# A change to a kernel

A Trainium2 kernel in raw Bass. Each change is traced through the code before it is run; then its result is given, and at the end why.

## The inputs

From the reference program:

~~~python
D_MODEL = 1024
BATCH = 1
SEQ = 1024
DEPTH = 1
CTX_LEN = 256
GRID_W = 64
D_MIX = D_MODEL
W_A = D_MIX // 4
W_B = D_MIX // 4
W_C = D_MIX // 4
W_D = D_MIX - W_A - W_B - W_C
MLSTM_HEADS = 4
MLSTM_HD = W_A // MLSTM_HEADS
MLSTM_CHUNK = 64
SGU_GROUPS = 4
SGU_GD = W_B // SGU_GROUPS
SGU_CHUNK = 128
CONV_WIDTH = 31
CONV_PAD = CONV_WIDTH // 2
S5_P = 16
S5_GROUPS = W_D // S5_P
S5_N = 64
D_FF = -(-8 * D_MODEL // (3 * 256)) * 256
ALPHA = (2 * DEPTH) ** 0.25
BETA = (8 * DEPTH) ** -0.25
LN_EPS = 1e-5
OFF_B = 4 * W_A + 4 * MLSTM_HEADS
OFF_C = OFF_B + 2 * W_B
OFF_D = OFF_C + 2 * W_C
P_IN = OFF_D + W_D
_first_inputs = first_inputs
_narrow_inputs = first_inputs
EPS = 1e-6
CONV_WIDTH_2 = 4
MIX_WIDTH = 2 * D_MODEL
ATT_HEAD_DIM = 64
ATT_WIDTH = MIX_WIDTH // 4
ATT_HEADS = ATT_WIDTH // ATT_HEAD_DIM
Q_BLOCK = 128
SSD_HEAD_DIM = 64
SSD_WIDTH = MIX_WIDTH // 2
SSD_HEADS = SSD_WIDTH // SSD_HEAD_DIM
SSD_GROUPS = 2
SSD_STATE = 128
SSD_CHUNK = 128
DT_MIN = 0.001
def setup_inputs(seed=0):
    out = dict(first_inputs(seed))
    for name, value in second_inputs(seed + 1).items():
        if name != "x":
            out[name + "_2"] = value
    return out
def setup_inputs(seed=0):
    import zlib
    import numpy as np
    out = dict(_drawn_inputs(seed))
    spreads = {}
    factors = {'s5_glu_b': 8.0,
     'norm_g_2': 6.458,
     'q_norm_g_2': 8.0,
     'k_norm_g_2': 8.0,
     'forget_b_2': 8.0,
     'ssd_conv_b_2': 64.0,
     'ssd_dt_bias_2': 2.919,
     'ssd_d_2': 200.0,
     'ssd_norm_g_2': 47.361,
     'lru_conv_b_2': 8.0,
     'lru_w_a_2': 6.585,
     'lru_b_a_2': 200.0,
     'lru_w_x_2': 3.319,
     'lru_b_x_2': 64.0}
    for name, (base, spread) in spreads.items():
        noise = np.random.default_rng([zlib.crc32(name.encode()), seed]).standard_normal(out[name].shape)
        drawn = base * np.exp(spread * noise) if base else spread * noise
        out[name] = jnp.asarray(drawn.astype(out[name].dtype))
    for name, factor in factors.items():
        out[name] = (out[name] * factor).astype(out[name].dtype)
    return out
~~~

## The kernel

This version passes the check below. Parts that the changes do not touch are left out, as marked.

~~~python
import math
from contextlib import ExitStack, contextmanager
import concourse.bass as bass
from concourse import mybir
P = 128
F32 = mybir.dt.float32
ALU = mybir.AluOpType
ACT = mybir.ActivationFunctionType
AX = mybir.AxisListType.X
PSB = 512
D = 1024
KT = D // P
T = 1024
NT = T // P
HALF = 512
# ... lines 16 to 19 left out
O_Q, O_K, O_V, O_O, O_G = 0, W_MIX, 2 * W_MIX, 3 * W_MIX, 4 * W_MIX
O_B = O_G + 4 * HEADS
O_C = O_B + 2 * W_MIX
# ... lines 23 to 35 left out
ATT_W, ATT_H, ATT_HD = 512, 8, 64
SSD_W, SSD_H, SSD_P, SSD_G, SSD_N, SSD_C = 1024, 16, 64, 2, 128, 128
# ... lines 38 to 40 left out
Q_OFF, K_OFF, V_OFF, ZA_OFF = 0, ATT_W, 2 * ATT_W, 3 * ATT_W
# ... lines 42 to 49 left out
MT = MIX_W // P
# ... lines 51 to 60 left out
    def view(self, at, *shape, parts=P):
        n = math.prod(shape)
        assert at + n <= self.size, (at, shape)
        if at < X0:
            assert at + n <= X0
            v = self.t[0:parts, at:at + n]
        else:
            v = self.work[0:parts, at - X0:at - X0 + n]
        if len(shape) == 2:
            v = v.rearrange("p (a b) -> p a b", b=shape[1])
        elif len(shape) == 3:
            v = v.rearrange("p (a b c) -> p a b c", b=shape[1], c=shape[2])
        return v
# ... lines 74 to 87 left out
SIZE = 52800
# ... lines 89 to 117 left out
        free = sorted(nc.released_uncleared_semaphores)
# ... lines 119 to 127 left out
def semaphores(nc, S, ctx, prefix, names):
    n = len(names.split())
    if S.group is None:
        clear_if_used_up(nc, n)
    used_semaphores[0] += n
    return Named({n: ctx.enter_context(nc.semaphore(f"{prefix}_{n}")) for n in names.split()})
# ... lines 134 to 160 left out
def rounded(nc, S, name, at, *shape):
    return nc.alloc_sbuf_tensor_at(name, [P, *shape], FR, offset=S.base + 4 * at)
def psum(nc, ctx, name, *shape):
    return ctx.enter_context(nc.psum_tensor(name, [P, *shape], F32))
def col(S, name, i=0, n=1, parts=slice(0, P)):
    at, _ = COL[name]
# ... lines 167 to 171 left out
        self.nc, self.S, self.chunks, self.ring, self.rows = nc, S, list(range(first, last)), ring, rows
# ... lines 173 to 212 left out
        at, _ = COL["b_mod"]
# ... lines 214 to 220 left out
        A = S.arena
        xtok = A.view(Z0, NT, D)
        ctok = A.view(Z0 + NT * D, NTC, D)
        rows = A.view(Z0 + 10 * D, 3, P)
# ... lines 225 to 324 left out
        self.engine, self.sem, self.n = engine, sem, 0
# ... lines 326 to 341 left out
    A = S.arena
# ... lines 343 to 347 left out
    rows = A.view(C0, N * P)[0:8, :]
    first = A.view(WR0 + 500, 1)[0:8, :]
# ... lines 350 to 476 left out
def stage_mlstm(nc, I, S):
    A = S.arena
# ... lines 479 to 485 left out
    W = A.view(z, 4, 4 * P)
    z += 4 * 4 * P
    sums = A.view(z, NT, 8 * V1)
# ... lines 489 to 497 left out
    part = (slice(0, 64), slice(64, 128))
    order = [NT, NT + 1] + list(range(NT))
    with memory(S) as ctx:
# ... lines 501 to 504 left out
        with block_of(nc, S) as block:
# ... lines 506 to 616 left out
            def _(dve):
# ... lines 618 to 623 left out
                for n in range(NT - 1):
                    for d in range(2):
                        i, to = (n, n + 1) if d == 0 else (NT - 1 - n, NT - 2 - n)
# ... lines 627 to 667 left out
                to = S.htok.rearrange("p i (a e) d -> p i a e d", e=2)
# ... lines 669 to 671 left out
    A = S.arena
# ... lines 673 to 729 left out
    A = S.arena
# ... lines 731 to 737 left out
    V.pw = [A.view(z + i * DT * 9, 9, DT) for i in range(2)]
# ... lines 739 to 744 left out
    V.T = [A.view(SV0, S5G, P), A.view(X0 + V.N_CA, S5G, P)]
# ... lines 746 to 756 left out
def stage_front(nc, I, S):
    V = s5_views(S)
    A = S.arena
    DT, NS = 2 * KT, S5CC + S5C
    w = I["w_in"].rearrange("l (k p) n -> p (l k) n", p=P)
    tiles = [8, 9, 10, 11, 6, 7, 4, 5, 2, 3, 0, 1]
    first = [O_Q, O_Q + P, O_K, O_K + P, O_O, O_O + P, O_B, O_B + P] + [O_C + i * P for i in range(4)]
# ... lines 764 to 772 left out
        jobs.append((lambda k, tok=tok: S.hT[:, k, tok], lambda k: wt[:, k, 272:528], P, 256, "sv", i))
    for i in range(NT):
        tok = slice(i * P, (i + 1) * P)
        jobs.append((lambda k, tok=tok: S.hT[:, k, tok], lambda k: wt[:, k, 0:272], P, 272, "vg", i))
    for i in range(NTC):
        tok = slice(i * P, (i + 1) * P)
        jobs.append((lambda k, tok=tok: S.ctxT[:, k, tok], lambda k: wt[:, k, 0:272], P, 272, "vg", NT + i))
    for j in range(S5L):
        jobs.append((lambda k, j=j: S.hT[:, k, j::S5L], lambda k: wd[:, k, :], P, 256, "s5", j))
    for j in range(S5L):
        jobs.append((lambda k, j=j: S.ctxT[:, k, j::S5L], lambda k: wd[:, k, :], S5CC, 256, "s5c", j))
    for i in range(NTC):
        tok = slice(i * P, (i + 1) * P)
        jobs.append((lambda k, tok=tok: S.ctxT[:, k, tok], lambda k: wk[:, k, :], P, W_MIX, "kc", i))
# ... lines 787 to 789 left out
    at = SV0
    br = [A.view(at + i * 128, KT, S5P) for i in range(2)]
    crow = [A.view(at + 256 + i * P, P) for i in range(2)]
# ... lines 793 to 802 left out
    G, GD = 4, 64
# ... lines 804 to 812 left out
    with memory(S) as ctx:
# ... lines 814 to 822 left out
        cut = [slice(0, HALF), slice(HALF, T)]
        gated_bank = lambda q: pt[:, :] if q == 2 else pa[:, q % 3, :]
        with block_of(nc, S) as block:
# ... lines 826 to 862 left out
            def _(pe):
# ... lines 864 to 873 left out
                def job(n):
                    sta, mov, rows, cols, kind, _ = jobs[n]
# ... lines 876 to 886 left out
                def impulses():
                    pe.wait_ge(p.ca, 1)
                    for d in range(2):
                        for b in range(4):
# ... lines 891 to 893 left out
                            for i in range(4):
                                gr = 8 * (b // 2) + 2 * i + b % 2
                                part, t = slice(64 * (gr % 2), 64 * (gr % 2) + 64), d * KT + gr // 2
# ... lines 897 to 1048 left out
            def _(dve):
                step = Chain(dve, p.dve)
                def rate_powers():
# ... lines 1052 to 1072 left out
                    pw = lambda a, b: tuple(v[:, a:b, :] for v in V.pw)
# ... lines 1074 to 1249 left out
def stage_s5(nc, I, S):
    V = s5_views(S)
    A = S.arena
# ... lines 1253 to 1262 left out
    rows = [A.view(H0 + 6 * T + i * HALF, HALF)[0:2, :] for i in range(2)]
# ... lines 1264 to 1266 left out
    with memory(S) as ctx:
# ... lines 1268 to 1270 left out
        pv = psum(nc, ctx, "s6_v", 2, PSB)
        po = psum(nc, ctx, "s6_o", 2, PSB)
        pm = psum(nc, ctx, "s6_m", PSB)
        pt = psum(nc, ctx, "s6_t", PSB)
        with block_of(nc, S) as block:
# ... lines 1276 to 1290 left out
            def _(pe):
# ... lines 1292 to 1327 left out
                for b in range(4):
                    if b >= 2:
                        pe.wait_ge(s.gelu, b - 1)
                    for i in range(4):
                        g = 8 * (b // 2) + 2 * i + b % 2
                        o = po[:, b % 2, i * P:(i + 1) * P]
                        part = slice(64 * (g % 2), 64 * (g % 2) + 64)
                        pe.matmul(o, V.UT[:, g, S5CC:NS], K[:, g, :], start=True, stop=False)
                        for d in range(2):
                            t = d * KT + g // 2
                            first = S5P if d == 0 else 0
# ... lines 1339 to 1419 left out
    A = S.arena
# ... lines 1421 to 1463 left out
def stage_back(nc, I, S):
    here = lambda name, at, *shape: nc.alloc_sbuf_tensor_at(name, [P, *shape], F32, offset=S.base + 4 * at)
    h_part = S.first_half
    at = X0 + TILE8
# ... lines 1468 to 1480 left out
    gate = here("gate", at + 4 * HALF, 2, HALF)
# ... lines 1482 to 1489 left out
    cut = [slice(0, HALF), slice(HALF, T)]
# ... lines 1491 to 1508 left out
    with ExitStack() as ctx:
# ... lines 1510 to 1514 left out
        po, pn = others[:, 0:2, :], others[:, 2:4, :]
        next_part = SsdProjection(nc, I, S, ctx, pi, others, [w_raw[:, i].rearrange("p k c -> p (k c)") for i in range(2)],
                                  s.lo, s.used, s.hid_lo, sent)
        with nc.Block() as block:
# ... lines 1519 to 1619 left out
            def _(act):
# ... lines 1621 to 1696 left out
                for half in range(2):
                    base = first_of(half)
# ... lines 1699 to 1744 left out
            def _(dve):
# ... lines 1746 to 1853 left out
                for half in range(2):
                    base = first_of(half)
# ... lines 1856 to 1936 left out
FX0 = FD0 + 256
# ... lines 1938 to 1941 left out
        self.part = rounded(nc, S, f"{name}_part", at + 2 * cap, slots, 2, cap)
# ... lines 1943 to 1953 left out
    A = S.arena
# ... lines 1955 to 1959 left out
class SsdProjection:
    QN, N_SC, N, CAP = 256, 12, 20, 1088
    def __init__(self, nc, I, S, ctx, ps, pt, raw, raw_taken, slot_taken, small_free, stored):
        self.nc, self.I, self.S, self.ps, self.pt, self.raw = nc, I, S, ps, pt, raw
        self.raw_taken, self.slot_taken, self.small_free, self.stored = raw_taken, slot_taken, small_free, stored
        A = S.arena
# ... lines 1966 to 1983 left out
    def part(self, n):
# ... lines 1985 to 2029 left out
    def tile(self, pe, n, h):
        s, S, u = self.s, self.S, self.unit(n, h)
# ... lines 2032 to 2034 left out
        part = [self.part_of(n, a, KT, P) for a in range(2)]
# ... lines 2036 to 2043 left out
        s, S, ps, pt = self.s, self.S, self.ps, self.pt
# ... lines 2045 to 2138 left out
        nc, S, s, V = self.nc, self.S, self.s, self.V
        taps = lambda m, k: col(S, "ssd_conv_w_2", 12 * k + m)
        step = Chain(dve, s.dve)
# ... lines 2142 to 2176 left out
def stage_lru(nc, I, S):
    A = S.arena
    w = I["w_in_2"].rearrange("l (k p) n -> p (l k) n", p=P)
    xc, r, g, m2 = (A.view(Z0 + i * 4 * T, 4, T) for i in range(4))
    W = Pieces(nc, S, "lj", Z0 + 16 * T, 4, T)
# ... lines 2182 to 2188 left out
    with memory(S) as ctx:
# ... lines 2190 to 2194 left out
        with block_of(nc, S) as block:
# ... lines 2196 to 2212 left out
            def _(pe):
                def tile(n):
                    pe.wait_ge(s.lo, n + 1)
                    part = [W.part_of(n, a, KT, P) for a in range(2)]
# ... lines 2217 to 2228 left out
                for n in range(16):
                    gate, m, h = n // 8, (n // 2) % 4, n % 2
# ... lines 2231 to 2239 left out
            def _(act):
# ... lines 2241 to 2268 left out
                for n in range(16):
                    gate, m, h = n // 8, (n // 2) % 4, n % 2
                    act.wait_ge(s.mm, n + 1)
                    nc.scalar.activation((r, g)[gate][:, m, h * HALF:(h + 1) * HALF], pg[:, n % 4, :], ACT.Sigmoid,
                                         bias=col(S, ("lru_b_a_2", "lru_b_x_2")[gate], m)).then_inc(s.gates, 1)
# ... lines 2274 to 2290 left out
            def _(dve):
# ... lines 2292 to 2304 left out
                dve.wait_ge(s.exped, 2)
# ... lines 2306 to 2309 left out
                for n in range(4):
                    lo(n + 2)
                    dve.wait_ge(s.free, 2 * n + 2)
# ... lines 2313 to 2338 left out
                for m in range(4):
                    dve.wait_ge(s.free, 10 + 2 * m)
                    nc.vector.tensor_tensor(m2[:, m, :], m2[:, m, :], z[m], ALU.mult).then_inc(s.mixed, 1)
def stage_project_att(nc, I, S):
    A = S.arena
# ... lines 2344 to 2346 left out
    W = Pieces(nc, S, "aj", VB0 + 6 * T, 4, 4 * FW)
    qk = A.view(QK0, 8, T)
    za = A.view(ZA0, 4, T)
# ... lines 2350 to 2356 left out
    one = A.view(C0 + T, T)[0:ATT_H, :]
    halves = [1, 0]
    first = [m * P for m in range(8)] + [ZA_OFF + m * P for m in range(4)]
# ... lines 2360 to 2364 left out
    with memory(S) as ctx:
        s = semaphores(nc, S, ctx, "aj", "r0 r1 hi lo done free bias act exped dve logs rows one squared mean eps root")
        ps = psum(nc, ctx, "aj_ps", 4, PSB)
        pm = psum(nc, ctx, "aj_m", 2, PSB)
        pr = psum(nc, ctx, "aj_r", 2, PSB)
        raw = (s.r0, s.r1)
        with block_of(nc, S) as block:
            @block.sync
            def _(sp):
                for n in range(N):
                    if n >= 2:
                        sp.wait_ge(s.lo, n - 1)
                    if n < 4:
# ... lines 2378 to 2381 left out
                        if n < 2:
                            sp.dma_start(dst[:, :, VN:], w[:, rows, F_OFF:F_OFF + ATT_H]).then_inc(raw[n % 2], 16)
# ... lines 2384 to 2386 left out
                    if n == 1:
                        sp.dma_start(fb, I["forget_b_2"].broadcast_to([P, ATT_H])).then_inc(s.bias, 16)
            @block.tensor
            def _(pe):
# ... lines 2391 to 2397 left out
                for x in range(2):
                    n = 2 * x
                    pe.wait_ge(s.lo, n + 2)
                    for i in range(NT):
                        u = NT * x + i
                        if u >= 4:
                            pe.wait_ge(s.free, u - 3)
# ... lines 2405 to 2410 left out
                for n in range(4, N):
                    m = n - 4
                    pe.wait_ge(s.lo, n + 1)
                    part = [W.part_of(n, a, KT, P) for a in range(2)]
                    for h in range(2):
                        u = U0 + 2 * m + h
                        pe.wait_ge(s.free, u - 3)
# ... lines 2418 to 2430 left out
            def _(act):
# ... lines 2432 to 2441 left out
                for x in range(2):
                    for i in range(NT):
# ... lines 2444 to 2448 left out
                        nc.scalar.activation(v[:, i, 2 * c:2 * c + 2, 0:3:2, :],
                                             ps[:, u % 4, 0:VN].rearrange("p (a e d) -> p a e d", e=2, d=ATT_HD),
                                             ACT.Copy).then_inc(s.free, 1)
                    if x == 0:
# ... lines 2453 to 2455 left out
                        nc.scalar.activation(e, e, ACT.Exp).then_inc(s.exped, 1)
                        act.wait_ge(s.exped, 1)
                        nc.scalar.activation(ln, e, ACT.Ln, bias=1.0).then_inc(s.exped, 1)
                for m in range(12):
                    if m + 6 < N:
                        hi(m + 6)
                    for h in range(2):
                        u = U0 + 2 * m + h
                        act.wait_ge(s.done, u + 1)
                        if m < 8:
                            nc.scalar.activation(qk[:, m, h * HALF:(h + 1) * HALF], ps[:, u % 4, :], ACT.Copy)\
                                .then_inc(s.free, 1)
                        else:
                            nc.scalar.activation(za[:, m - 8, h * HALF:(h + 1) * HALF], ps[:, u % 4, :], ACT.Silu)\
                                .then_inc(s.free, 1)
                    if m < 8:
                        act.wait_ge(s.free, U0 + 2 * m + 2)
                        if m:
                            act.wait_ge(s.mean, m)
                        nc.scalar.activation(sq, qk[:, m, :], ACT.Square).then_inc(s.squared, 1)
# ... lines 2476 to 2478 left out
            def _(dve):
# ... lines 2480 to 2488 left out
                dve.wait_ge(s.free, NT)
                dve.wait_ge(s.bias, 16)
                step(nc.vector.tensor_tensor(f, f, fb.unsqueeze(1).broadcast_to([P, NT, ATT_H]), ALU.add))
                step(nc.vector.tensor_scalar(ww, f, -1.0, None, ALU.mult))
                nc.vector.tensor_tensor(e, ww, f, ALU.min).then_inc(s.act, 1)
                dve.wait_ge(s.exped, 2)
                log1p_tail(step, nc, e, ln, ww, ww)
                step(nc.vector.tensor_scalar(f, f, 0.0, None, ALU.min))
                nc.vector.tensor_tensor(ww, ww, f, ALU.subtract).then_inc(s.logs, 1)
                step(nc.vector.memset(one, 1.0))
                step(nc.vector.tensor_scalar(gq, col(S, "q_norm_g_2"), ATT_HD ** -0.5, None, ALU.mult))
                def divide(m):
                    dve.wait_ge(s.mean, m + 1)
                    nc.vector.tensor_scalar(rs[:, m % 2, :], pm[:, :, :].rearrange("p a b -> p (a b)"), EPS, None, ALU.add)\
                        .then_inc(s.eps, 1)
                    dve.wait_ge(s.root, m + 1)
                    step(nc.vector.reciprocal(rs[:, m % 2, :], rs[:, m % 2, :]))
                    g = gq if m < 4 else col(S, "k_norm_g_2")
                    step(nc.vector.scalar_tensor_tensor(out=qk[:, m, :], in0=qk[:, m, :], scalar=g, in1=rs[:, m % 2, :],
                                                        op0=ALU.mult, op1=ALU.mult))
                for m in range(12):
                    if m + 6 < N:
                        lo(m + 6)
                    if m == 2:
                        dve.wait_ge(s.rows, 1)
                        nc.vector.tensor_tensor_scan(S.crow, one, pr[0:ATT_H, :, :].rearrange("p a b -> p (a b)"), 0.0,
                                                     ALU.mult, ALU.add)
                    if 1 <= m <= 8:
                        divide(m - 1)
def stage_attention(nc, I, S):
    A = S.arena
    NP, G = ATT_H // 2, 4
    qk = A.view(QK0, 8, T)
# ... lines 2522 to 2543 stand in the diff
    def scores_of(n):
        p, g = halves[n]
        return [(p, i, c) for i in range(G * g, G * g + G) for c in range(g + 1)]
# ... lines 2547 to 2759 stand in the diff
                            if n >= 2:
                                dve.wait_ge(s.turned, n - 1)
                            xs = X[:, G * (n % 2):G * (n % 2) + G, :].rearrange("p i (e r) -> p i e r", e=2)
                            nc.vector.tensor_copy(xs[:, :, :, 0], hi32[:, n % 2, :, :])
                            nc.vector.tensor_tensor(xs[:, :, :, 1], nm[:, n % 2, :, :], hi32[:, n % 2, :, :],
# ... lines 2765 to 2780 stand in the diff
    zs = A.view(ZS0, NT, SSD_W)
    xt = A.view(XT0, NT, SSD_W)
    bt = A.view(BT0, NT, SSD_G * SSD_N)
    xc = A.view(XC0, 12, T)
    V = ssd_small(S)
    dt, adt, ea, ds, et, dsk = V.dt, V.adt, V.ea, V.ds, V.et, V.dsk
    at = XC0
    R = A.view(at, SSD_H, P)
# ... lines 2789 to 2796 left out
    mix = A.view(ZS0, NT, SSD_W)
    with memory(S) as ctx:
        s = semaphores(nc, S, ctx, "ss", "dve sent R G gm seg E M xdt xds Y off st_mm st upd y_ok sq ms root"
                                      " gated turned out n")
        pa = psum(nc, ctx, "ss_a", 4, PSB)
        pd = psum(nc, ctx, "ss_d", 2, PSB)
        po = psum(nc, ctx, "ss_o", 2, PSB)
        with block_of(nc, S) as block:
            @block.sync
            def _(sp):
                for c in range(NC):
                    sp.wait_ge(s.out, c + 1)
                    sp.dma_start(S.kept_mix[0][:, c * SSD_W:(c + 1) * SSD_W], mix[:, c, :]).then_inc(s.sent, 16)
# ... lines 2810 to 2846 left out
            def _(pe):
                def turn(c):
# ... lines 2849 to 2853 left out
                for c in range(NC):
# ... lines 2855 to 2860 left out
                    mm.then_inc(s.G, 1)
# ... lines 2862 to 2889 left out
            def _(dve):
# ... lines 2891 to 2900 left out
                for c in range(NC):
                    dve.wait_ge(s.G, c + 1)
# ... lines 2903 to 2942 left out
def stage_out(nc, I, S):
    A = S.arena
# ... lines 2945 to 2947 left out
    W = Pieces(nc, S, "fo", Z0 + 16 * T, 2, 2 * T)
# ... lines 2949 to 2960 left out
    order = list(range(4, 12)) + list(range(4)) + list(range(12, 16))
    with memory(S) as ctx:
        s = semaphores(nc, S, ctx, "fo", "r0 r1 hi lo lru mhi mlo done x0 x1 sum turned copied o0 o1")
# ... lines 2964 to 2966 left out
        with block_of(nc, S) as block:
# ... lines 2968 to 2990 left out
            def _(pe):
                def turn(n):
# ... lines 2993 to 2999 left out
                for n in range(KT):
                    pe.wait_ge(s.lo, n + 1)
                    part = [W.part_of(n, a, MT, P) for a in range(2)]
# ... lines 3003 to 3017 left out
            def _(act):
# ... lines 3019 to 3031 left out
                for n, q in enumerate(slots):
# ... lines 3033 to 3036 left out
                    nc.scalar.activation(HI[q // 4][:, q % 4, :], A.view(H0 + q * T, T), ACT.Copy).then_inc(s.mhi, 1)
# ... lines 3038 to 3044 left out
            def _(dve):
# ... lines 3046 to 3056 left out
                for n in range(KT):
# ... lines 3058 to 3060 left out
                    for h in range(2):
                        u = 2 * n + h
                        cut = slice(h * HALF, (h + 1) * HALF)
# ... lines 3064 to 3067 left out
def mixer_views(S):
    A = S.arena
    S.xT = A.view(X0, KT, T)
    S.ctxT = A.view(C0, KT, TC)
    S.z = A.view(Z0, Z_TILES, T)
    S.kct = A.view(KC0, NTC, W_MIX)
    S.vt = A.view(VT0, (NT + NTC) * HEADS, HD + 1)
    S.gates = A.view(GT0, NT + NTC, 16)
    S.sv = A.view(SV0, NT, W_MIX)
    S.u5 = A.view(U50, S5G, S5L, S5P)
    S.u5c = A.view(U5C0, S5G, S5L, S5P)
    S.htok = A.view(Z0 + 10 * T, NT * HEADS, HD).rearrange("p (i h) d -> p i h d", h=HEADS)
    S.crow = A.view(C0, T)[0:ATT_H, :]
def build(nc, I, out, upto=99, dumps=()):
    used_semaphores[0] = 0
    with ExitStack() as ctx:
        S = Views()
        S.group = None
        S.base = -(-nc.sbuf_base // 32) * 32
        arena = ctx.enter_context(nc.sbuf_tensor("arena", [P, X0], F32))
        A = S.arena = Arena(arena, SIZE)
        S.ident, S.ones, S.mean, S.t_le, S.t_ge, S.t_lt, S.t_gt, S.blk = (
            A.view(m, P) for m in (M_IDENT, M_ONES, M_MEAN, M_TLE, M_TGE, M_TLT, M_TGT, M_BLK))
        S.cols = A.view(M_COLS, N_COLS)
        S.mod = A.view(M_MOD, 48, 2)
        S.cs = A.view(M_CS, KT, 2)
        S.sc1 = A.view(M_SC1, KT, 2)
        S.sc2 = A.view(M_SC2, KT)
        S.x_w, S.x_b, S.h_w, S.h_b = (A.view(M_WX + 8 * i, KT) for i in range(4))
        S.hT = A.view(H0, KT, T)
        S.yT = S.hT
        S.a = A.view(M_SMALL, NT + NTC, 8)
        S.expn = A.view(M_SMALL + 80, NT, 8)
        S.u = A.view(M_SMALL + 144, NT + NTC, 8)
        S.w_in = A.view(M_SMALL + 224, NT, 8).rearrange("p i (e a d) -> p i e a d", e=2, a=2)
        S.floor = A.view(M_SMALL + 288, NT, 8).rearrange("p i (e a d) -> p i e a d", e=2, a=2)
        S.decay = A.view(M_SMALL + 352, NT, 4)
        S.M = [A.view(H0 + d * T, T)[0:8, :] for d in range(2)]
# ... lines 3106 to 3111 stand in the diff
        S.h2 = lambda part, k, at, n: S.first_half[:, part, k, at:at + n] if at < HALF else \
            S.second_half[:, k, part * HALF + at - HALF:part * HALF + at - HALF + n]
        n = 0
        for number, phase in enumerate(PHASES):
            with ExitStack() as memory_of_phase:
                A.work = memory_of_phase.enter_context(nc.sbuf_tensor(f"work_{number}", [P, SIZE - X0], F32))
                mixer_views(S)
                for stage in phase:
                    if n < upto:
                        stage(nc, I, S)
                    n += 1
                for i, (d, at, k) in enumerate(dumps):
# ... lines 3124 to 3132 left out
def kernel(**inputs):
# ... lines 3134 to 3138 left out
    for name, a in inputs.items():
        a = _np.ascontiguousarray(a)
        arrays[f"in_{name}"] = a
        args[name] = nc.dram_tensor(f"in_{name}", a.shape, F32, kind="ExternalInput").ap()
    out = nc.dram_tensor("out_0", _OUT, F32, kind="ExternalOutput").ap()
    build(nc, args, out)
    return _run(nc, [arrays], core_ids=[0]).results[0]["out_0"]
~~~

## The check

Each version is built for the chip and then run in the instruction-level simulator with its race detector on. The run must end, and the outputs must be finite and agree with the reference within bounds. A version can fail by a data race, a semaphore race, a deadlock, NaN or inf, wrong values, a read of memory that it has not written, or a refusal by the build. The simulator fills memory that was never written with NaN and refuses most reads of bytes that still belong to an earlier tile.

## Change 1, to the kernel above

~~~diff
--- before.py
+++ after.py
@@ -2522,22 +2522,27 @@
     v = A.view(VB0, NT * NP, VW).rearrange("p (i a) w -> p i a w", i=NT)
     za = A.view(ZA0, 4, T)
     mix = A.view(MA0, 4, T)
-    cb = A.view(FX0, 4, T)
-    cd = A.view(FX0 + 4 * T, 4, T)
+    qk_r = [rounded(nc, S, f"at_qk{m}", FX0 + m * T, T) for m in range(8)]
     PT = A.view(FX0 + 8 * T, 6, HALF)
-    assert FX0 + 11 * T <= SIZE
+    c_r = rounded(nc, S, "at_c", FX0 + 11 * T, T)
+    sm = A.view(FX0 + 12 * T, 2, HALF)
+    assert FX0 + 13 * T <= SIZE
     X = A.view(ML0, 2 * G, P)
     num = A.view(ML0 + T, 2, HALF)
     inv = A.view(ML0 + 2 * T, 2, HALF)
     MR = rounded(nc, S, "at_MR", ML0 + 3 * T, 2, HALF)
     at = C0 + T
     ones_r = rounded(nc, S, "at_ones", at, P)
-    hi = rounded(nc, S, "at_hi", at + 128, 2, G, 2)
+    ident_r = rounded(nc, S, "at_ident", at + 128, P)
+    late_r = rounded(nc, S, "at_late", at + 256, P)
+    early_r = rounded(nc, S, "at_early", at + 384, P)
+    pick_r = rounded(nc, S, "at_pick", at + 512, ATT_H)
+    hi = rounded(nc, S, "at_hi", at + 528, 2, G, 2)
     hi32 = hi[:, :, :, :].bitcast(F32)
-    no = A.view(at + 160, P)
-    ct = A.view(at + 288, NT, ATT_H)
-    mx = A.view(at + 352, 2 * G * 2, 3).rearrange("p (x i e) n -> p x i e n", x=2, e=2)
-    nm = A.view(at + 400, 2 * G, 2).rearrange("p (x i) e -> p x i e", x=2)
+    ct = A.view(at + 560, NT, ATT_H)
+    mx = A.view(at + 624, 2 * G * 2, 2).rearrange("p (x i e) n -> p x i e n", x=2, e=2)
+    nm = A.view(at + 656, 2 * G, 2).rearrange("p (x i) e -> p x i e", x=2)
+    r16 = A.view(at + 688, 2, 64)[0:16]
     part = (slice(0, 64), slice(64, 128))
     halves = [(p, g) for p in range(NP) for g in range(2)]
     H = len(halves)
@@ -2547,213 +2552,219 @@
     def weights_of(n):
         p, g = halves[n]
         return [(p, g, j) for j in range(G * g + G)]
-    order = []
-    for n in range(H + 1):
-        first = []
-        if n < H:
-            if n % 2 == 0:
-                first += [("row", (halves[n][0], e)) for e in range(2)]
-            first += [("max", u) for u in scores_of(n)]
-        second = [("soft", u) for u in weights_of(n - 1)] if n else []
-        late = 2 if second else 0
-        a = b = 0
-        while a < len(first) or b < len(second):
-            if a < len(first) and (b >= len(second) - late or a * max(1, len(second) - late) <= b * len(first)):
-                order.append((n, *first[a]))
-                a += 1
-            else:
-                if a == len(first) and n < H and (a, b) != (0, 0) and ("turn", n) not in [(o[1], o[2]) for o in order]:
-                    order.append((n, "turn", n))
-                order.append((n - 1, *second[b]))
-                b += 1
-        if n < H and ("turn", n) not in [(o[1], o[2]) for o in order]:
-            order.append((n, "turn", n))
-    max_units = [u for n in range(H) for u in scores_of(n)]
+    order = [(0, "max", u) for u in scores_of(0)] + [(0, "turn", None)] + [(1, "max", u) for u in scores_of(1)]
+    for n in range(H):
+        ahead = scores_of(n + 2) if n + 2 < H else []
+        for b, u in enumerate(weights_of(n)):
+            order.append((n, "soft", u))
+            if b == 1 and n + 1 < H:
+                order.append((n + 1, "turn", None))
+            if ahead:
+                order.append((n + 2, "max", ahead[b]))
+    max_units = [(n, *u) for n, kind, u in order if kind == "max"]
     soft_units = [u for n in range(H) for u in weights_of(n)]
     nth_max = {u: k for k, u in enumerate(max_units)}
     nth_soft = {u: k for k, u in enumerate(soft_units)}
-    last_max = [nth_max[scores_of(n)[-1]] for n in range(H)]
     last_soft = [nth_soft[weights_of(n)[-1]] for n in range(H)]
     def key_width(i, c):
         return min(HALF, (i + 1) * P - c * HALF)
-    def key_parts(i, c):
-        w = key_width(i, c)
-        return (w, False) if (c + 1) * HALF <= i * P else (w - P, True)
+    def ends(i, c):
+        return (c + 1) * HALF > i * P
     def query_columns(g, j):
         return max(0, (j - G * g) * P)
     with memory(S) as ctx:
-        s = semaphores(nc, S, ctx, "at", "set ct ctc rows rowsc masked scores logits m hi x turned mr soft diag exped pv"
-                                         " num inv out back")
-        pr = psum(nc, ctx, "at_s", 2, PSB)
-        pw = psum(nc, ctx, "at_w", 4, PSB)
+        s = semaphores(nc, S, ctx, "at", "set ct ctc q_r consts scores logits m hi x turned mr soft exped pv num sums to"
+                                         " fro0 fro1 rec away bcast zaed inv out back")
+        fro = (s.fro0, s.fro1)
+        pr = psum(nc, ctx, "at_s", 3, PSB)
+        pw = psum(nc, ctx, "at_w", 3, PSB)
         po = psum(nc, ctx, "at_o", 2, PSB)
+        banks, freed = {}, []
+        for n, kind, u in order:
+            if kind == "max":
+                k = nth_max[(n, *u)]
+                for e in range(2):
+                    banks[(n, u, e)] = len(freed)
+                    freed.append((s.logits, 2 * k + e + 1))
+            elif kind == "turn":
+                banks[(n, "turn")] = len(freed)
+                freed.append((s.mr, n + 1))
         with block_of(nc, S) as block:
             @block.sync
             def _(sp):
                 sp.dma_start(A.view(H0, TILE8), S.kept_mix[0]).then_inc(s.back, 16)
+                for n in range(H - 1):
+                    sp.wait_ge(s.sums, 2 * n + 2)
+                    for e in range(2):
+                        sp.dma_start(S.sums[0][n, e:e + 1, :], sm[64 - 64 * e:65 - 64 * e, n % 2, :]).then_inc(s.to, 16)
+                    sp.wait_ge(s.to, 32 * n + 32)
+                    if n >= 2:
+                        sp.wait_ge(s.away, 16 * n - 16)
+                    sp.dma_start(r16[:, n % 2, :], S.sums[0][n].rearrange("e (q s) -> (e q) s", s=64))\
+                        .then_inc(fro[n % 2], 16)
                 sp.wait_ge(s.back, 16)
             @block.tensor
             def _(pe):
                 for i in range(NT):
                     t = pe.transpose(po[:, 0, 8 * i:8 * i + 8], S.crow[:, i * P:(i + 1) * P], S.ident[0:8, 0:8])
                 t.then_inc(s.ct, 1)
+                def free(x):
+                    if x >= 3:
+                        pe.wait_ge(*freed[x - 3])
                 def values(k):
                     p, g, j = soft_units[k]
                     a = query_columns(g, j)
                     pe.wait_ge(s.exped, 2 * k + 2)
                     if j == 0 and p + g:
-                        pe.wait_ge(s.num, 4 * (2 * p + g))
+                        pe.wait_ge(s.num, 2 * (2 * p + g))
+                        pe.wait_ge(s.sums, 2 * (2 * p + g))
                     if k == 0:
                         pe.wait_ge(s.ctc, 1)
                     for e in range(2):
                         mm = pe.matmul(po[:, e, a:HALF], v[:, j, p, 64 * e:64 * e + 128], PT[:, 2 * (k % 3) + e, a:HALF],
                                        start=(j == 0), stop=(j == G * g + G - 1))
                     mm.then_inc(s.pv, 1)
+                pe.wait_ge(s.consts, 1)
+                pe.wait_ge(s.set, 1)
                 for n, kind, u in order:
-                    if kind == "row":
-                        p, e = u
-                        if p or e:
-                            pe.wait_ge(s.rowsc, 2 * p + e)
-                        if p and not e:
-                            pe.wait_ge(s.mr, 2 * p)
-                        for c in range(2):
-                            mm = pe.matmul(pr[:, c, :], S.ident[0:ATT_H, 2 * p + e:2 * p + e + 1].broadcast_to([ATT_H, P]),
-                                           S.crow[:, c * HALF:(c + 1) * HALF], start=True, stop=True)
-                        mm.then_inc(s.rows, 1)
-                    elif kind == "max":
+                    if kind == "max":
                         p, i, c = u
-                        k = nth_max[u]
                         w = key_width(i, c)
-                        pe.wait_ge(s.rowsc, 2 * p + 2)
-                        if k:
-                            pe.wait_ge(s.logits, k)
-                        if n and i % G == 0 and c == 0:
-                            pe.wait_ge(s.mr, n)
+                        pe.wait_ge(s.q_r, 2 * p + 2)
+                        x = [banks[(n, u, e)] % 3 for e in range(2)]
                         for e in range(2):
-                            mm = pe.matmul(pr[:, e, 0:w], qk[part[e], p, i * P:(i + 1) * P],
-                                           qk[part[e], 4 + p, c * HALF:c * HALF + w], start=True, stop=True)
-                        mm.then_inc(s.scores, 1)
+                            free(banks[(n, u, e)])
+                            pe.matmul(pr[:, x[e], 0:w], qk_r[p][part[e], i * P:(i + 1) * P],
+                                      qk_r[4 + p][part[e], c * HALF:c * HALF + w], start=True, stop=False)
+                        for e in range(2):
+                            mm = pe.matmul(pr[:, x[e], 0:w], pick_r[0:40, 2 * p + e:2 * p + e + 1].broadcast_to([40, P]),
+                                           c_r[0:40, c * HALF:c * HALF + w], start=False, stop=not ends(i, c))
+                            if ends(i, c):
+                                mm = pe.matmul(pr[:, x[e], w - P:w], ident_r[:, :], late_r[:, :], start=False, stop=True)
+                            mm.then_inc(s.scores, 1)
                     elif kind == "turn":
                         pe.wait_ge(s.x, n + 1)
+                        free(banks[(n, "turn")])
                         for i in range(G):
-                            t = pe.transpose(pr[:, 0, i * P:(i + 1) * P], X[:, G * (n % 2) + i, :], S.ident)
+                            t = pe.transpose(pr[:, banks[(n, "turn")] % 3, i * P:(i + 1) * P], X[:, G * (n % 2) + i, :], S.ident)
                         t.then_inc(s.turned, 1)
                     else:
                         p, g, j = u
                         k = nth_soft[u]
                         a = query_columns(g, j)
-                        if k >= 2:
-                            pe.wait_ge(s.exped, 2 * k - 2)
+                        diagonal = j >= G * g
                         if j == 0:
                             pe.wait_ge(s.mr, n + 1)
-                        if k == 0:
-                            pe.wait_ge(s.set, 1)
+                        y = [(2 * k + e) % 3 for e in range(2)]
                         for e in range(2):
-                            pe.matmul(pw[:, 2 * (k % 2) + e, a:HALF], ones_r[part[e], :], MR[part[e], n % 2, a:HALF],
+                            if 2 * k + e >= 3:
+                                pe.wait_ge(s.exped, 2 * k + e - 2)
+                            pe.matmul(pw[:, y[e], a:HALF], ones_r[part[e], :], MR[part[e], n % 2, a:HALF],
                                       start=True, stop=False)
                         for e in range(2):
-                            mm = pe.matmul(pw[:, 2 * (k % 2) + e, a:HALF], qk[part[e], 4 + p, j * P:(j + 1) * P],
-                                           qk[part[e], p, g * HALF + a:(g + 1) * HALF], start=False, stop=True)
-                        mm.then_inc(s.soft, 1)
+                            mm = pe.matmul(pw[:, y[e], a:HALF], qk[part[e], 4 + p, j * P:(j + 1) * P],
+                                           qk[part[e], p, g * HALF + a:(g + 1) * HALF], start=False, stop=not diagonal)
+                            if not diagonal:
+                                mm.then_inc(s.soft, 1)
+                        if diagonal:
+                            for e in range(2):
+                                pe.matmul(pw[:, y[e], a:a + P], ident_r[:, :], early_r[:, :], start=False, stop=True)\
+                                    .then_inc(s.soft, 1)
                         if k:
                             values(k - 1)
                 values(len(soft_units) - 1)
             @block.scalar
             def _(act):
+                nc.scalar.activation(qk_r[4][:, :], qk[:, 4, :], ACT.Copy).then_inc(s.q_r, 1)
                 act.wait_ge(s.ct, 1)
                 nc.scalar.activation(ct, po[:, 0, 0:64].rearrange("p (i h) -> p i h", h=ATT_H), ACT.Copy)\
                     .then_inc(s.ctc, 1)
                 act.wait_ge(s.ctc, 1)
                 def numerators(n):
-                    p, g = halves[n]
                     act.wait_ge(s.pv, last_soft[n] + 1)
                     if n >= 2:
                         act.wait_ge(s.out, n - 1)
                     for e in range(2):
                         nc.scalar.activation(num[part[e], n % 2, :], po[part[e], e, :], ACT.Copy).then_inc(s.num, 1)
-                        nc.scalar.activation(inv[part[e], n % 2, :], po[part[1 - e], e, :], ACT.Copy).then_inc(s.num, 1)
                 for n, kind, u in order:
-                    if kind == "row":
-                        p, e = u
-                        act.wait_ge(s.rows, 2 * p + e + 1)
-                        if p >= 2:
-                            act.wait_ge(s.logits, last_max[2 * p - 3] + 1)
-                        nc.scalar.activation(cb[:, 2 * (p % 2) + e, :], pr[:, :, :].rearrange("p a b -> p (a b)"),
-                                             ACT.Copy).then_inc(s.rowsc, 1)
-                    elif kind == "turn":
+                    if kind == "turn":
                         act.wait_ge(s.turned, n + 1)
                         if n >= 2:
-                            act.wait_ge(s.soft, last_soft[n - 2] + 1)
-                        nc.scalar.activation(MR[:, n % 2, :], pr[:, 0, :], ACT.Copy).then_inc(s.mr, 1)
+                            act.wait_ge(s.soft, 2 * last_soft[n - 2] + 2)
+                        nc.scalar.activation(MR[:, n % 2, :], pr[:, banks[(n, "turn")] % 3, :], ACT.Copy).then_inc(s.mr, 1)
                     elif kind == "soft":
                         p, g, j = u
                         k = nth_soft[u]
                         a = query_columns(g, j)
-                        act.wait_ge(s.soft, k + 1)
-                        if j >= G * g:
-                            act.wait_ge(s.diag, G * n + j - G * g + 1)
                         if k >= 3:
                             act.wait_ge(s.pv, k - 2)
                         for e in range(2):
-                            nc.scalar.activation(PT[:, 2 * (k % 3) + e, a:HALF], pw[:, 2 * (k % 2) + e, a:HALF],
+                            act.wait_ge(s.soft, 2 * k + e + 1)
+                            nc.scalar.activation(PT[:, 2 * (k % 3) + e, a:HALF], pw[:, (2 * k + e) % 3, a:HALF],
                                                  ACT.Exp, bias=ct[:, j, 2 * p + e:2 * p + e + 1]).then_inc(s.exped, 1)
                         if j == 0 and n:
                             numerators(n - 1)
+                        if j == 1 and g == 0 and p < NP - 1:
+                            nc.scalar.activation(qk_r[p + 1][:, :], qk[:, p + 1, :], ACT.Copy).then_inc(s.q_r, 1)
+                        if j == 3 and g == 0 and p < NP - 1:
+                            nc.scalar.activation(qk_r[5 + p][:, :], qk[:, 5 + p, :], ACT.Copy).then_inc(s.q_r, 1)
                 numerators(H - 1)
+                for e in range(2):
+                    nc.scalar.activation(inv[part[e], (H - 1) % 2, :], po[part[1 - e], e, :], ACT.Copy).then_inc(s.num, 1)
             @block.gpsimd
             def _(pool):
                 pool.memset(ones_r[:, :].bitcast(F32), 1.0).then_inc(s.set, 1)
-                def gate(n):
-                    p, g = halves[n]
+                for n, (p, g) in enumerate(halves):
                     cut = slice(g * HALF, (g + 1) * HALF)
-                    pool.wait_ge(s.inv, 2 * n + 2)
-                    pool.tensor_tensor(mix[:, p, cut], num[:, n % 2, :], za[:, p, cut], ALU.mult).then_inc(s.out, 1)
-                for n, kind, u in order:
-                    if kind == "row":
-                        p, e = u
-                        pool.wait_ge(s.rowsc, 2 * p + e + 1)
-                        if p >= 2:
-                            pool.wait_ge(s.logits, last_max[2 * p - 3] + 1)
-                        pool.affine_select(out=cd[:, 2 * (p % 2) + e, :].rearrange("p (i s) -> p i s", s=P),
-                                           in_=cb[:, 2 * (p % 2) + e, :].rearrange("p (i s) -> p i s", s=P),
-                                           compare_op=ALU.is_ge, fill=-1e30, base=0, pattern=[[0, NT], [-1, P]],
-                                           channel_multiplier=1).then_inc(s.masked, 1)
-                    elif kind == "turn" and n >= 2:
-                        gate(n - 2)
-                gate(H - 2)
-                gate(H - 1)
+                    pool.wait_ge(s.num, 2 * n + 2)
+                    pool.tensor_tensor(num[:, n % 2, :], num[:, n % 2, :], za[:, p, cut], ALU.mult).then_inc(s.zaed, 1)
+                    if n < H - 1:
+                        pool.wait_ge(s.rec, n + 1)
+                        pool.dma_start(S.sums[1][n].rearrange("e (q s) -> (e q) s", s=64), r16[:, n % 2, :])\
+                            .then_inc(s.away, 16)
+                        pool.wait_ge(s.away, 16 * n + 16)
+                        if n >= 2:
+                            pool.wait_ge(s.out, n - 1)
+                        for e in range(2):
+                            pool.dma_start(inv[part[e], n % 2, :], S.sums[1][n, e:e + 1, :].broadcast_to([64, HALF]))\
+                                .then_inc(s.bcast, 16)
+                        pool.wait_ge(s.bcast, 32 * n + 32)
+                        pool.wait_ge(s.zaed, n + 1)
+                        pool.tensor_tensor(mix[:, p, cut], num[:, n % 2, :], inv[:, n % 2, :], ALU.mult).then_inc(s.out, 1)
             @block.vector
             def _(dve):
                 step = Chain(dve, s.hi)
-                step(nc.vector.tensor_scalar(no, S.t_le, -1.0, 1e30, ALU.add, ALU.mult))
+                nc.vector.tensor_copy(qk_r[0][:, :], qk[:, 0, :]).then_inc(s.q_r, 1)
+                step(nc.vector.memset(c_r[0:40, :].bitcast(F32), 0.0))
+                nc.vector.tensor_copy(c_r[0:8, :], S.crow)
+                nc.vector.tensor_copy(ident_r[:, :], S.ident)
+                nc.vector.tensor_scalar(late_r[:, :], S.t_ge, -1.0, 1e30, ALU.add, ALU.mult)
+                nc.vector.tensor_scalar(early_r[:, :], S.t_le, -1.0, 1e30, ALU.add, ALU.mult)
+                nc.vector.tensor_tensor(pick_r[0:40, :], S.ident[0:40, 0:8], S.ident[0:40, 32:40], ALU.add)
                 step(nc.vector.memset(X, 0.0))
                 step(nc.vector.memset(mx, -3.0e38))
-                def divide(n):
-                    dve.wait_ge(s.num, 4 * n + 4)
-                    nc.vector.reciprocal(inv[:, n % 2, :], inv[:, n % 2, :]).then_inc(s.inv, 1)
-                    dve.wait_ge(s.inv, 2 * n + 1)
-                    nc.vector.tensor_tensor(num[:, n % 2, :], num[:, n % 2, :], inv[:, n % 2, :], ALU.mult)\
-                        .then_inc(s.inv, 1)
+                nc.vector.tensor_tensor(c_r[32:40, :], S.crow, c_r[0:8, :].bitcast(F32), ALU.subtract).then_inc(s.consts, 1)
+                def sums(n):
+                    dve.wait_ge(s.pv, last_soft[n] + 1)
+                    if n >= 2:
+                        dve.wait_ge(s.to, 32 * n - 32)
+                    for e in range(2):
+                        row = slice(64 - 64 * e, 65 - 64 * e)
+                        nc.vector.tensor_copy(sm[row, n % 2, :], po[row, e, :]).then_inc(s.sums, 1)
+                def reciprocals(n):
+                    dve.wait_ge(fro[n % 2], 16 * (n // 2 + 1))
+                    nc.vector.reciprocal(r16[:, n % 2, :], r16[:, n % 2, :]).then_inc(s.rec, 1)
                 for n, kind, u in order:
                     if kind == "max":
                         p, i, c = u
-                        k = nth_max[u]
-                        before, ends = key_parts(i, c)
-                        dve.wait_ge(s.scores, k + 1)
-                        dve.wait_ge(s.masked, 2 * p + 2)
+                        k = nth_max[(n, *u)]
+                        w = key_width(i, c)
                         for e in range(2):
-                            row = 2 * (p % 2) + e
-                            if before:
-                                r = nc.vector.tensor_tensor_reduce(
-                                    pr[:, e, 0:before], pr[:, e, 0:before], cb[:, row, c * HALF:c * HALF + before], 1.0,
-                                    -3.0e38, ALU.add, ALU.max, mx[:, n % 2, i % G, e, c:c + 1])
-                            if ends:
-                                r = nc.vector.tensor_tensor_reduce(
-                                    pr[:, e, before:before + P], pr[:, e, before:before + P], cd[:, row, i * P:(i + 1) * P], 1.0,
-                                    -3.0e38, ALU.add, ALU.max, mx[:, n % 2, i % G, e, 2:3])
-                        r.then_inc(s.logits, 1)
-                        if k == last_max[n]:
-                            dve.wait_ge(s.logits, k + 1)
+                            dve.wait_ge(s.scores, 2 * k + e + 1)
+                            nc.vector.tensor_reduce(mx[:, n % 2, i % G, e, c:c + 1], pr[:, banks[(n, u, e)] % 3, 0:w], AX,
+                                                    ALU.max).then_inc(s.logits, 1)
+                        if u == scores_of(n)[-1]:
+                            dve.wait_ge(s.logits, 2 * k + 2)
                             step(nc.vector.tensor_reduce(nm[:, n % 2, :, :], mx[:, n % 2, :, :, :], AX, ALU.max,
                                                          negate=True))
                             step(nc.vector.tensor_copy(hi[:, n % 2, :, :], nm[:, n % 2, :, :]))
@@ -2765,16 +2776,17 @@
                                                     ALU.subtract).then_inc(s.x, 1)
                     elif kind == "soft":
                         p, g, j = u
-                        k = nth_soft[u]
-                        if j >= G * g:
-                            a = query_columns(g, j)
-                            dve.wait_ge(s.soft, k + 1)
-                            b = pw[:, 2 * (k % 2):2 * (k % 2) + 2, a:a + P]
-                            nc.vector.tensor_tensor(b, b, no.unsqueeze(1).broadcast_to([P, 2, P]), ALU.add)\
-                                .then_inc(s.diag, 1)
+                        if j == 0 and n >= 2:
+                            reciprocals(n - 2)
                         if j == 1 and n:
-                            divide(n - 1)
-                divide(H - 1)
+                            sums(n - 1)
+                reciprocals(H - 2)
+                n, (p, g) = H - 1, halves[H - 1]
+                dve.wait_ge(s.num, 2 * H + 2)
+                nc.vector.reciprocal(inv[:, n % 2, :], inv[:, n % 2, :]).then_inc(s.inv, 1)
+                dve.wait_ge(s.inv, 1)
+                dve.wait_ge(s.zaed, H)
+                nc.vector.tensor_tensor(mix[:, p, g * HALF:(g + 1) * HALF], num[:, n % 2, :], inv[:, n % 2, :], ALU.mult)
 def stage_ssd(nc, I, S):
     A = S.arena
     NC, HG = T // SSD_C, SSD_H // SSD_G
@@ -3106,6 +3118,7 @@
         S.out = out
         S.kept = [nc.dram_tensor(f"kept_{i}", (P, TILE8), F32, kind="Internal").ap() for i in range(2)]
         S.spill = nc.dram_tensor("spilled", (P, 10752), F32, kind="Internal").ap()
+        S.sums = [nc.dram_tensor(f"sums_{i}", (2 * ATT_H, 2, HALF), F32, kind="Internal").ap() for i in range(2)]
         S.kept_mix = [nc.dram_tensor(f"kept_mix_{i}", (P, k * T), F32, kind="Internal").ap() for i, k in enumerate((8, 4))]
         S.first_half = rounded(nc, S, "h_part", X0, 2, KT, HALF)
         S.second_half = rounded(nc, S, "h2_part", H0, KT, T)
~~~

### Trace

1. Hunks in order.
   - Views: `cb`, `cd` and `no` go. New are `qk_r` (8 tiles at FX0 to FX0+8T), `c_r` at FX0+11T, `sm` at FX0+12T, `ident_r`, `late_r`, `early_r`, `pick_r` and `r16`. `hi`, `ct`, `mx` and `nm` move.
   - `order` is rebuilt: maxima run two halves ahead. `max_units` is now keyed by `(n, *u)`.
   - Semaphores: rows, rowsc, masked and diag go; q_r, consts, sums, to, fro0, fro1, rec, away, bcast and zaed arrive.
   - PSUM: `pr` 3, `pw` 3, `po` 2 banks.
   - Sync: sums go out to DRAM and back into `r16`.
   - PE: a rotation of three banks, and row and mask terms added by matmul.
   - ACT: copies of q and k into `qk_r`, and only numerators, with `inv` for the last half alone.
   - Pool: gate, DMA out, broadcast back, product.
   - DVE: constants, plain `tensor_reduce` maxima, sums, reciprocals.
   - Build: `S.sums` in DRAM.

2. Small region after `at = C0 + T`. The pieces are ones 0–128, ident 128–256, late 256–384, early 384–512, pick 512–520, hi 528–544, ct 560–624, mx 624–656, nm 656–672, r16 688–816. Nothing overlaps, and 816 is below T = 1024, the extent the earlier `one` view used. The assertion `FX0 + 13 * T <= SIZE` depends on FX0, whose definition rests on FD0, which is left out; no sum can be formed. PSUM totals 3+3+2 = 8 banks, which is exactly what a partition has.

3. Constants. `step(nc.vector.memset(c_r[0:40, :].bitcast(F32), 0.0))` precedes `tensor_copy(c_r[0:8, :], S.crow)`. Row block 32:40 reads `c_r[0:8]` after two further `step` calls on the in-order Vector queue. Could the copy still be in flight there? The Trainium skill says a same-engine read after write needs a semaphore or one intervening op; the later memset of `mx` carries an increment that comes after the copy on a strict FIFO. The body of Chain is left out; its use as increment plus wait fits the name and its use here. `pick_r` has ones at rows h and 32+h, so a matmul over 40 rows adds the high and low parts of c, with rows 8–31 zero. The PE waits for `s.consts` 1, which comes last in that group.

4. Masks. `late_r` is `(t_ge - 1) * 1e30`, added through the identity to the last 128 columns when `ends(i, c)`. `early_r` does the same for the weights at columns a to a+P. Each accumulation group starts with `start=True` in its own bank, so no other group clears its bits.

5. The order list, by hand. NP = 4 and H = 8, with halves[0] = (0,0), halves[1] = (0,1), halves[2] = (1,0). `scores_of(0)` has 4 units, `scores_of(1)` has 8. The list begins: 4 maxima of n=0, turn 0, 8 maxima of n=1. Then comes the loop at n=0: `ahead = scores_of(2)`, four units (1,0,0), (1,1,0), (1,2,0), (1,3,0). Hence: soft (0,0,0), max (1,0,0), soft (0,0,1), turn 1, max (1,1,0), soft (0,0,2), and so on. Lengths match for g=1 too (8 and 8), so `ahead[b]` stays in range.

6. Banks. Each max takes two running numbers and each turn one; `free(x)` waits for the release of number x-3. Number 3 (second unit, e=1) waits for `s.logits` 1, the first unit's e=0. DVE reduces e=0 as soon as `s.scores` reaches 1, which the PE posts without needing a further bank. The first unit goes through, and turn 0 has number 8, waiting for number 5, logits 6, posted after the third unit. No stall here.

7. The new semaphore q_r. Who raises it? ACT once at the start for `qk_r[4]`, DVE once at the start for `qk_r[0]`; after that only ACT, inside its soft branch: `if j == 1 and g == 0 and p < NP - 1` copies `qk_r[p + 1]`, and `if j == 3 and g == 0 and p < NP - 1` copies `qk_r[5 + p]`. Two engines share it, but ACT's third increment comes after PE work that waits for 2, so the wait for 2 can be met only by the first two.

8. Does that supply the PE in time? The PE's max branch has `pe.wait_ge(s.q_r, 2 * p + 2)`. For p=0 it asks 2, which arrives. For p=1 it asks 4. The first p=1 unit in the list of step 5 is max (1,0,0), directly after soft (0,0,0). At that point q_r is 2.

9. ACT at the same moment. It has done turn 0, then soft (0,0,0): waits `s.soft` 1 and 2, both exponentials, j=0, n=0, so no numerators and no copy. Next in its order is soft (0,0,1), k=1: `act.wait_ge(s.soft, 2 * k + e + 1)` asks 3 before the exponential, and the copy of `qk_r[1]` stands after both exponentials. `s.soft` reaches at most 2 until the PE issues soft (0,0,1). That soft stands behind max (1,0,0) in the PE's program, and the max waits for q_r 4.

10. Is there any way out? The units of j=0 are diagonal (j >= G*g = 0), and each e posts `s.soft` once, giving 2, not 3. The PE handles its list in program order, and its wait is ahead of soft (0,0,1). DVE raises q_r only at the start; Pool and sync never touch it. The second copy, at j == 3, lies further still, after three more softs. So q_r stays at 2, the PE waits for 4, and ACT waits for `s.soft` 3. The cycle needs no particular timing.

11. Remaining places, briefly. The sums path: rows 64 and 0 of `po` hold the sums beside the numerators in `part[e]`, and `sm` uses the same start partitions. `r16` is 16 rows of 64, matching 2 × 512. `sp.wait_ge(s.sums, 2)` for n=0 is never met, since `sums(0)` comes in DVE's soft (1, j=1). `fro[n % 2]` separates the two in-flight loads. Pool's products use SBUF only. The order on `num` holds through `zaed` and `out`.

12. Weighing. The q_r cycle of steps 8–10 is certain on every schedule, and it is met in the first soft round of the stage, before any new sums traffic. The only thing that could precede it is the space assertion with its unseen FX0, or an unseen builder rule; no printed line points to either. The forecast is a hang: PE at q_r 4, ACT at soft 3.

Verdict before the run: it deadlocks (chance of passing: 3 in 100).

### Result

The version failed with a data race.

~~~text
PsumBankConflict: PSUM bank conflict (core 0): PE WRITE(at_s) and the earlier PE WRITE(at_s) both use PSUM bank 1, partitions 0-31, and nothing orders them: the earlier instruction is PE instruction #7978 and engine PE is only synchronized with PE instructions through #7968. PSUM collision: two Tensor Engine matmuls from different row tiles (stationary operands at SBUF partitions 64 and 0, tiling mode 64x128) write the same PSUM bank quadrant (partitions 0-127 and 0-127) without ordering. The PE array runs different row tiles of one tiling mode concurrently; on trn2 this is NRT error 1004 (PSUM_COLLISION) at 4 or more fp32 columns per matmul and silently wrong sums at 1-2 columns.
Prior Instruction I-14849 :  PE Matmult out=[dt.float32@at_s_set+512:[[1536, 128], [1, 128]]] in=[dt.float32r@at_qk4_14778_set+65536:[[1024, 64], [1, 128]], dt.float32r@at_qk0_14774_set+65536:[[1024, 64], [1, 128]]] start_tensor_calc=True stop_tensor_calc=False tile_size=(64, 128) tile_position=(64, 0) 
Current Instruction I-14852 :  PE Matmult out=[dt.float32@at_s_set+512:[[1536, 128], [1, 128]]] in=[dt.float32r@at_c_14782_set:[[1024, 40], [1, 128]], dt.float32r@at_pick_14788_set+1:[[8, 40], [0, 128]]] start_tensor_calc=False stop_tensor_calc=False tile_size=(64, 128) tile_position=(0, 0) 
~~~

## Trying a fix

The earlier write, I-14849, is the first unit's e=1 product: `qk_r` rows 64 to 127, tile (64, 0), into bank 1 of `at_s`. The current one, I-14852, adds `pick_r[0:40]` by `c_r[0:40]` to the same bank: 40 rows from partition 0 make row tile (0, 0). Both have tiling mode 64x128, and nothing orders different row tiles there. The new 40-row matmul set it off; e=0 shares its tile. A repair needs all 128 rows, as the `ident_r` term has, so that the tiling mode differs; zeros in the added rows change no sum, and no second copy of c is needed. Behind it, the `q_r` cycle of steps 8 to 10 holds: `qk_r[p + 1]` and `qk_r[5 + p]` must be copied before soft work of half 2p.

~~~diff
--- before.py
+++ after.py
@@ -2638,6 +2638,6 @@
                                       qk_r[4 + p][part[e], c * HALF:c * HALF + w], start=True, stop=False)
                         for e in range(2):
-                            mm = pe.matmul(pr[:, x[e], 0:w], pick_r[0:40, 2 * p + e:2 * p + e + 1].broadcast_to([40, P]),
-                                           c_r[0:40, c * HALF:c * HALF + w], start=False, stop=not ends(i, c))
+                            mm = pe.matmul(pr[:, x[e], 0:w], pick_r[:, 2 * p + e:2 * p + e + 1].broadcast_to([P, P]),
+                                           c_r[:, c * HALF:c * HALF + w], start=False, stop=not ends(i, c))
                             if ends(i, c):
                                 mm = pe.matmul(pr[:, x[e], w - P:w], ident_r[:, :], late_r[:, :], start=False, stop=True)
@@ -2693,4 +2693,7 @@
                             act.wait_ge(s.soft, 2 * last_soft[n - 2] + 2)
                         nc.scalar.activation(MR[:, n % 2, :], pr[:, banks[(n, "turn")] % 3, :], ACT.Copy).then_inc(s.mr, 1)
+                        if n % 2 == 0 and n // 2 < NP - 1:
+                            for m in (n // 2 + 1, n // 2 + 5):
+                                nc.scalar.activation(qk_r[m][:, :], qk[:, m, :], ACT.Copy).then_inc(s.q_r, 1)
                     elif kind == "soft":
                         p, g, j = u
@@ -2705,8 +2708,4 @@
                         if j == 0 and n:
                             numerators(n - 1)
-                        if j == 1 and g == 0 and p < NP - 1:
-                            nc.scalar.activation(qk_r[p + 1][:, :], qk[:, p + 1, :], ACT.Copy).then_inc(s.q_r, 1)
-                        if j == 3 and g == 0 and p < NP - 1:
-                            nc.scalar.activation(qk_r[5 + p][:, :], qk[:, 5 + p, :], ACT.Copy).then_inc(s.q_r, 1)
                 numerators(H - 1)
                 for e in range(2):
@@ -2736,10 +2735,10 @@
                 step = Chain(dve, s.hi)
                 nc.vector.tensor_copy(qk_r[0][:, :], qk[:, 0, :]).then_inc(s.q_r, 1)
-                step(nc.vector.memset(c_r[0:40, :].bitcast(F32), 0.0))
+                step(nc.vector.memset(c_r[:, :].bitcast(F32), 0.0))
                 nc.vector.tensor_copy(c_r[0:8, :], S.crow)
                 nc.vector.tensor_copy(ident_r[:, :], S.ident)
                 nc.vector.tensor_scalar(late_r[:, :], S.t_ge, -1.0, 1e30, ALU.add, ALU.mult)
                 nc.vector.tensor_scalar(early_r[:, :], S.t_le, -1.0, 1e30, ALU.add, ALU.mult)
-                nc.vector.tensor_tensor(pick_r[0:40, :], S.ident[0:40, 0:8], S.ident[0:40, 32:40], ALU.add)
+                nc.vector.tensor_tensor(pick_r[:, :], S.ident[:, 0:8], S.ident[:, 32:40], ALU.add)
                 step(nc.vector.memset(X, 0.0))
                 step(nc.vector.memset(mx, -3.0e38))
~~~

The c term now uses the whole array, as `ident_r` does, and `pick_r` is zero outside rows 0-7 and 32-39. Turns 0, 2 and 4 raise `q_r` to 4, 6 and 8, each before the maxima that ask for it; the first turn follows the wait for 2, so the shared count stays sound. No tile grows. The main risks are whether a change of tiling mode counts as ordering, which the message's wording supports, and a hidden fault in the new DMA traffic. Chance of passing: 77 in 100.

The patched version passed the check.

The pass bears out both faults' removal together; no run took the `q_r` hunk alone, and the patched version was not run on a chip. It cures the collision: the c term uses the full array, as the mask terms do. It gives up running that term beside a row tile at 64. "A repair needs all 128 rows" is too strict: for e=1, copies of the c and `pick_r` rows at partitions 64 to 103 would also keep each group on one row tile. "must be copied before soft work of half 2p" is too strict as well: copies after that half's first soft and before ACT's wait for the second would do.

## Why change 1 failed

The rule stands in the message and in the Trainium skill's PSUM page: two TensorE writes from different row tiles of one tiling mode into one bank × quadrant can run at once and collide when no synchronization orders them. Order of issue is no protection, and accumulation within one group is none either.

On a chip the fault is real too: by that page, error 1004 from 4 fp32 columns up, and these have 128 or more. Whether the full-array `ident_r` matmul issued between this pair separates them there is not run; units with `ends(i, c)` false lack it.

In the old kernel each score bank got one matmul per group, and the weights paired `ones_r[part[e], :]` with `qk[part[e], ...]`, so one row tile wrote each group.

The second fault's rule: a producer must not wait, in its own program order ahead of its increment, for work that stands behind its consumer's wait for that increment. The old kernel had no such copies; its PE read `qk` itself.

The trace in hindsight. Step 4 fell short: "Each accumulation group starts with `start=True` in its own bank, so no other group clears its bits." That sentence is true, but the step tested the accumulation flags only, and did not ask whether the matmuls inside one group use different row tiles. Step 3 even traced the 40 rows without comparing their start with 64.

Step 12 then ranked the hang first. Its sentence "The only thing that could precede it is the space assertion with its unseen FX0, or an unseen builder rule" is false: the colliding pair is in the very first max unit, before any soft, and its lines are printed.

The cycle of steps 8 to 10 holds on recount, but no run showed that hang. Step 7 has a slip of count: the third increment of `q_r` is ACT's second, not "ACT's third increment". It too comes after PE work that waits for 2, so the conclusion stands.

To carry over. When a change adds a matmul that writes a PSUM bank × quadrant which another matmul also writes, compare the start partitions and tile heights of their SBUF operands; different row tiles of one tiling mode can collide there unless synchronization orders them, even inside one accumulation group issued in order.
